# A change to a kernel

A Trainium2 kernel in Tile. Each change is traced through the code before it is run; then its result is given, and at the end why.

## The inputs

From the reference program:

~~~python
D_MODEL = 1024
BATCH = 1
SEQ = 512
DEPTH = 1
HG_HEADS = 4
HG_DK = 128
HG_DV = 128
HG_WIDTH = HG_HEADS * HG_DK
HG_CHUNK = 64
DA_HEADS = 4
DA_HEAD = 64
DA_VDIM = 2 * DA_HEAD
DA_QK_WIDTH = DA_HEADS * 2 * DA_HEAD
DA_WIDTH = DA_HEADS * DA_VDIM
Q_BLOCK = 128
ROPE_THETA = 10000.0
N_GROUPS = 4
EXPERTS_PER_GROUP = 8
N_EXPERTS = N_GROUPS * EXPERTS_PER_GROUP
TOP_K = 2
D_FF_EXPERT = 512
MOE_BLOCK = 128
EPS = 1e-6
IN_COLS = 4 * HG_WIDTH + 2 * DA_QK_WIDTH + DA_WIDTH + 2 * D_MODEL
N_MEM = 256
RMS_EPS = 1e-6
RW_HEADS = 8
RW_HEAD_DIM = 64
RW_WIDTH = RW_HEADS * RW_HEAD_DIM
RW_DECAY_LORA = 64
RW_AAA_LORA = 64
RW_GATE_LORA = 128
RW_GN_EPS = 64e-5
DSA_HEADS = 8
DSA_HEAD_DIM = 64
DSA_WIDTH = DSA_HEADS * DSA_HEAD_DIM
DSA_KV_RANK = 128
IDX_HEADS = 4
IDX_DIM = 64
IDX_TOPK_MAX = 256
X_HEADS = 4
X_HEAD_DIM = 256
X_WIDTH = X_HEADS * X_HEAD_DIM
N_EXPERTS_2 = N_GROUPS * EXPERTS_PER_GROUP
TOP_K_INNER = 2
D_EXPERT = 512
MOE_BLOCK_2 = 256
RW_COLS = sum(RW_SIZES)
def setup_inputs(seed=0):
    out = dict(first_inputs(seed))
    for name, value in second_inputs(seed + 1).items():
        if name != "x":
            out[name + "_2"] = value
    return out
def setup_inputs(seed=0):
    import zlib
    import numpy as np
    out = dict(_drawn_inputs(seed))
    spreads = {}
    factors = {'rw_w2_2': 5.525,
     'rw_a0_2': 3.102,
     'rw_k_k_2': 4.039,
     'rw_k_a_2': 3.235,
     'rw_ln_w_2': 3.67,
     'rw_ln_b_2': 5.35,
     'kv_norm_2': 5.374,
     'b_gate_2': 8.0,
     'norm_cross_2': 6.153,
     'norm_mem_2': 7.185,
     'b_router_g_2': 50.6,
     'b_router_e_2': 31.152,
     'norm_final_2': 7.755,
     'norm_ffn_2': 8.0}
    for name, (base, spread) in spreads.items():
        noise = np.random.default_rng([zlib.crc32(name.encode()), seed]).standard_normal(out[name].shape)
        drawn = base * np.exp(spread * noise) if base else spread * noise
        out[name] = jnp.asarray(drawn.astype(out[name].dtype))
    for name, factor in factors.items():
        out[name] = (out[name] * factor).astype(out[name].dtype)
    return out
~~~

## The kernel

This version passes the check below. Parts that the changes do not touch are left out, as marked.

~~~python
from contextlib import ExitStack
import itertools
import math
import numpy as np
import concourse.bass as bass
import concourse.tile as tile
from concourse import mybir
import concourse._compat as _compat
def _quiet(msg, *args, **kwargs):
    pass
_compat.warn_once_per_call_stack = _quiet
_compat.log.warn_once_per_call_stack = _quiet
# ... lines 13 to 16 left out
F32 = mybir.dt.float32
# ... lines 18 to 35 left out
def _blocks256(w, n_list):
# ... lines 37 to 39 left out
    return a if n == 8 else [np.concatenate(a[i:i + 2], axis=1) for i in range(0, len(a), 2)]
def _cols(v):
    return v.reshape(-1, 128).T
def _router(g, wg, we, bg, be):
    w = np.concatenate([g[wg][0], g[we][0]], axis=1)
    w = np.ascontiguousarray(w.reshape(8, 128, 36).transpose(1, 0, 2).reshape(128, 288))
    return w, np.concatenate([g[bg][0], g[be][0]]).reshape(1, 36)
def _experts(w1, w3, w2):
    out = np.empty((32, 6, 128, 4, 512), np.float32)
# ... lines 49 to 54 left out
class Pack:
    def __init__(self):
        self.parts, self.at, self.n = [], {}, 0
    def add(self, name, a):
        self.at[name] = (self.n, a.shape[1])
        self.n += a.shape[1]
        self.parts.append(a)
    def array(self):
        return np.ascontiguousarray(np.concatenate(self.parts, axis=1), dtype=np.float32)
def prep(inp):
    g = {k: np.asarray(v) for k, v in inp.items()}
    A = {}
    A["x"] = np.ascontiguousarray(g["x"].reshape(4, 128, D))
# ... lines 68 to 73 left out
    A["wd1"] = np.stack(s)
# ... lines 75 to 85 left out
    sw = lambda v: np.concatenate([v[32:], v[:32]])
    A["rows1"] = np.concatenate([qn, kn, sw(qn), sw(kn), g["da_lambda"][0].reshape(-1)]).reshape(1, -1)
    w = g["w_in_2"][0]
    misc = np.concatenate([w[:, 1536:1792], w[:, 2432:2688]], axis=1)
    s = _blocks(misc, [0])
    ck = np.concatenate([w[:, 2688:2756], np.zeros((D, 60), np.float32), w[:, 2304:2432]], axis=1)
# ... lines 92 to 99 left out
    A["wd2"] = np.stack(s)
# ... lines 101 to 106 left out
        p2.add(nm, _cols(g[nm][0]))
    p2.add("rw_r_k_2", _cols(g["rw_r_k_2"][0].reshape(-1)))
    A["cols2"] = p2.array()
    A["rows2"] = np.concatenate([g["kv_norm_2"][0], g["norm_final_2"]]).reshape(1, -1)
    A["mem"] = np.ascontiguousarray(g["mem_2"].reshape(2, 128, D))
    A["lora"] = np.concatenate([g["rw_w2_2"][0], g["rw_a2_2"][0]], axis=0)
    A["g2"] = np.ascontiguousarray(g["rw_g2_2"][0])
    A["wukv"] = np.ascontiguousarray(np.concatenate([g[n][0].reshape(128, 512) for n in ("w_uk_2", "w_uv_2")], axis=1))
    pos = np.arange(T, dtype=np.float32)
    inv = (10000.0 ** (-np.arange(32, dtype=np.float32) / 32)).astype(np.float32)
    ang = pos[:, None] * inv[None, :]
    cs = np.cos(ang).astype(np.float32)
    sn = np.sin(ang).astype(np.float32)
    rope = np.concatenate([cs, cs, -sn, sn], axis=1)
    A["rope"] = np.ascontiguousarray(rope.reshape(4, 128, 128).transpose(1, 0, 2).reshape(128, 512))
    c = Pack()
    c.add("ident", np.eye(128, dtype=np.float32))
    i64 = np.arange(64)
    c.add("inc64", np.tile((i64[None, :] >= i64[:, None]).astype(np.float32), (2, 1)))
    i = np.arange(128)
    c.add("negdiag", np.where(i[None, :] <= i[:, None], 0.0, NEG).astype(np.float32))
    cm = Pack()
    cm.add("iota", np.tile(np.arange(256, dtype=np.float32)[None], (128, 1)))
    cm.add("tri", (i[:, None] < i[None, :]).astype(np.float32))
    cm.add("pidx", i[:, None].astype(np.float32))
    cm.add("m64", np.tile(64.0 * np.arange(1, 8, dtype=np.float32)[None], (128, 1)))
    A["consts"] = c.array()
    A["constsm"] = cm.array()
    c2 = Pack()
# ... lines 136 to 141 stand in the diff
class Net:
    def __init__(self, tc, ins, out, at, dump=None):
        self.tc, self.nc, self.I, self.out, self.at = tc, tc.nc, ins, out, at
        self.dump = dump or {}
        self.es = ExitStack()
        self.pinned, self.late, self.moe_pool = False, None, None
        self.todo, self.ready, self.cur, self.rest, self.bufs = [], [], [], [], {}
        self.banks("a0", "a1", "a2", "a3")
    def d(self, name, ap):
        if name in self.dump:
            self.nc.gpsimd.dma_start(self.dump[name], ap)
    def split(self, hi, lo, src, scale=None, lo_eng=None):
        self.nc.scalar.activation(hi, src, AF.Copy)
        (lo_eng or self.nc.vector).tensor_sub(lo, src, hi.bitcast(F32))
    def mm3(self, out, l, r, start, stop):
        mm = self.mm
        mm(out, l[0], r[0], start=start, stop=False)
        mm(out, l[0], r[1], start=False, stop=False)
        mm(out, l[1], r[0], start=False, stop=stop)
    def pin(self, i):
        if self.pinned:
            self.tc.keep_in_program_order(i)
    def mm(self, *a, **k):
        self.pin(self.nc.tensor.matmul(*a, **k))
    def persistent(self):
        tc, nc, es = self.tc, self.nc, self.es
        self.P = es.enter_context(tc.tile_pool(name="persist", bufs=1))
        self.ps = es.enter_context(tc.tile_pool(name="ps", bufs=1, space=PSUM))
        P = self.P
# ... lines 171 to 178 left out
    def c(self, name):
        o, n = self.at["consts"][name]
        return self.cst[:, o:o + n]
# ... lines 182 to 185 left out
    def col(self, t, table, name):
        o, n = self.at[table][name]
        return t[:, o:o + n]
    def bank(self, tag, shape=(128, 512), bufs=1, dt=F32):
        if tag == "a":
            self.nbank = (self.nbank + 1) % len(self.bset)
            tag, bufs = self.bset[self.nbank], 1
        return self.ps.tile(list(shape), dt, name="ps_" + tag, tag=tag, bufs=bufs)
# ... lines 194 to 208 left out
        self._square(vector, junk, self.acc[:, t, i * 512:(i + 1) * 512], self.nq[:, i, t:t + 1])
    def sqrt_table(self):
        self.tc.keep_in_program_order(self.nc.scalar.activation(self.nq[:, 2, 0:1], self.eps, AF.Sqrt))
    def row_scale(self):
        nc, nq = self.nc, self.nq
        with self.tc.high_priority():
            nc.vector.tensor_add(nq[:, 2, :], nq[:, 0, :], nq[:, 1, :])
            nc.scalar.activation(nq[:, 2, :], nq[:, 2, :], AF.Sqrt, scale=1.0 / D, bias=self.eps)
            nc.vector.reciprocal(self.r, nq[:, 2, :])
    def _norm4(self, outs):
        with self.tc.high_priority():
            for t in range(4):
                r = self.r[:, t:t + 1]
                if t == 1:
                    self.nc.scalar.activation(outs[t], self.acc[:, t, :], AF.Copy, scale=r)
                else:
                    self.nc.vector.tensor_scalar(outs[t], self.acc[:, t, :], r, None, op0=ALU.mult)
    def _norm_tp(self, xs, gain, hi, lo):
        nc = self.nc
        w = len(xs) * 128
        banks = [self.bank(c + str(i)) for c in "da" for i in range(4)]
        for t, x in enumerate(xs):
            for k, b in enumerate(banks):
                nc.tensor.transpose(b[:, t * 128:(t + 1) * 128], x[:, k * 128:(k + 1) * 128], self.c("ident"))
        for k, b in enumerate(banks):
            nc.scalar.activation(hi[:, k, :w], b[:, :w], AF.Copy, scale=gain[:, k:k + 1])
            nc.vector.scalar_tensor_tensor(lo[:, k, :w], b[:, :w], gain[:, k:k + 1], hi[:, k, :w].bitcast(F32),
                                           op0=ALU.mult, op1=ALU.subtract)
    def tok_sums(self, b, sq, c, ind):
# ... lines 238 to 254 stand in the diff
        t = pool.tile([128, k, 512], F32, name="wslot", tag=tag, bufs=self.bufs.get((pool, tag)))
        src = src.rearrange("p (k n) -> p k n", k=k)
        self.nc.sync.dma_start(t[:, :, :n], src[:, :, :n])
        if n:
            self.rest.append((t[:, :, n:], src[:, :, n:]))
        return t
    def plan(self, items, first, turn):
        assert not self.todo
        self.todo = [x if isinstance(x, tuple) else (x, None) for x in items]
        self.where = itertools.chain(first, itertools.cycle(turn))
    def ahead(self, n):
        while self.todo and len(self.ready) < n:
            pool, tag = next(self.where)
            pool = {"late": self.late, "moe": self.moe_pool}.get(pool, pool)
            src, c = self.todo.pop(0)
            self.ready.append(self.wslot(src, pool, tag, c))
            if not self.todo:
                for t, src in self.rest:
                    self.nc.sync.dma_start(t, src)
                self.rest = []
    def next(self):
        self.ahead(1)
        return self.ready.pop(0)
    def row(self):
        if not self.cur:
            t = self.next()
            self.cur = [t[:, k, :] for k in range(t.shape[1])]
        return self.cur.pop(0)
    def dense(self, *a, **k):
        for _ in self.dense_steps(*a, **k):
# ... lines 285 to 319 left out
    def dense1(self, rings, late):
        tc, nc, I = self.tc, self.nc, self.I
# ... lines 322 to 324 left out
        B = ex.enter_context(tc.tile_pool(name="d1b", bufs=1, side="right"))
        wk = es.enter_context(tc.tile_pool(name="d1w", bufs=1))
        self.plan(halves(I["wd1"], 0, 27), [], [(es.enter_context(tc.tile_pool(name="ring1", bufs=2)), "wslot")])
        k4 = lambda shape: B.tile(shape, F32, name="k4", bufs=2)
        k2 = lambda shape: wk.tile(shape, F32, name="k2", bufs=3)
        k3 = lambda shape: B.tile(shape, F32, name="k3", bufs=4)
# ... lines 331 to 333 left out
        for t in range(4):
            nc.sync.dma_start(xin[:, t, :], I["x"][t])
        nc.scalar.dma_start(self.c("ident"), I["consts"][:, 0:128])
        o, n = self.at["cols2"]["norm_mem_2"]
        self.nmem = A.tile([128, 8], F32, name="nmem")
        nc.gpsimd.dma_start(self.nmem, I["cols2"][:, o:o + n])
        n = sum(v[1] for v in self.at["cols1"].values())
        cols = A.tile([128, n], F32, name="cols1")
        nc.scalar.dma_start(cols, I["cols1"])
        col = lambda nm: self.col(cols, "cols1", nm)
        ident = self.c("ident")
# ... lines 345 to 349 left out
        self._norm_tp([xin[:, t, :] for t in range(4)], col("norm_mix"), hT[0], hT[1])
# ... lines 351 to 357 left out
        for t in range(2):
            nc.sync.dma_start(mn[:, t, :], I["mem"][t])
        tmp = big("gt3", (128, 2048))
        rows = tmp[:, 0:512]
        r1 = I["rows1"]
        nc.sync.dma_start(rows, bass.AP(tensor=r1.tensor, offset=r1.offset, ap=[[0, 128], [1, 512]]))
        rope = tmp[:, 512:1024].rearrange("p (t n) -> p t n", t=4)
        nc.sync.dma_start(rope, I["rope"].rearrange("p (t n) -> p t n", t=4))
        lb = A.tile([128, 6, 4], F32, name="lb")
        o, n = self.at["cols1"]["hg_lb0"]
        nc.sync.dma_start(lb[:, 4:6, :], I["cols1"][:, o:o + 2 * n].rearrange("p (a n) -> p a n", a=2))
        nc.sync.dma_start(self.cst[:, 128:], I["consts"][:, 128:])
        for t in range(2):
            self._norm_tile(mn[:, t, :], mn[:, t, :], wk, junk=mT[:, 4 * t:4 * t + 4, :].rearrange("p k n -> p (k n)"))
        for k in range(8):
            b = self.bank("a", (128, 256))
            for t in range(2):
                nc.tensor.transpose(b[:, t * 128:(t + 1) * 128], mn[:, t, k * 128:(k + 1) * 128], ident)
# ... lines 376 to 380 left out
        g4 = rows[:, 0:256].rearrange("p (s i d) -> p s i d", s=2, i=2)
        for i in range(2):
            nc.gpsimd.tensor_mul(cc[:, :, i, :], rope[:, :, 0:64], g4[:, 0, i][:, None, :].broadcast_to([128, 4, 64]))
            nc.gpsimd.tensor_mul(sx[:, :, i, :], rope[:, :, 64:128], g4[:, 1, i][:, None, :].broadcast_to([128, 4, 64]))
        lm = A.tile([128, 8], F32, name="lm")
        lt = k2([128, 2, 64])
        l4 = rows[:, 256:512].rearrange("p (a b d) -> p a b d", a=2, b=2)
# ... lines 388 to 403 left out
        nc.vector.tensor_scalar(gh[:, 0:1], col("hg_out_norm"), 0.5, None, op0=ALU.mult)
        nc.vector.tensor_scalar(gh[:, 1:2], col("da_out_norm"), 1.0 - (0.8 - 0.6 * math.exp(0.0)), None, op0=ALU.mult)
# ... lines 406 to 410 left out
        nc.vector.tensor_copy(idb, ident)
# ... lines 412 to 420 left out
        for t in range(4):
            nv = raw[:, t, :].rearrange("p (i h d) -> p i h d", i=2, h=8)
            nc.vector.tensor_mul(nv, nv, rr[:, t][:, :, :, None].broadcast_to([128, 2, 8, 64]))
            a = k4([128, 2, 8, 64])
            bt = k4([128, 2, 8, 64])
            for i in range(2):
                nc.vector.tensor_mul(a[:, i], nv[:, i], cc[:, t, i][:, None, :].broadcast_to([128, 8, 64]))
                for s in range(2):
                    d0 = slice(s * 32, s * 32 + 32)
                    d1 = slice(32 - s * 32, 64 - s * 32)
                    nc.gpsimd.tensor_mul(bt[:, i, :, d0], nv[:, i, :, d1],
                                         sx[:, t, i, d0][:, None, :].broadcast_to([128, 8, 32]))
            nc.vector.tensor_add(a, a, bt)
            for i in range(2):
                b = self.bank("a")
                for h in range(4):
                    nc.tensor.transpose(b[:, h * 128:(h + 1) * 128],
                                        a[:, i, 2 * h:2 * h + 2, :].rearrange("p h d -> p (h d)"), ident)
                nc.scalar.activation(qkT[:, i, :, t * 128:(t + 1) * 128], b.rearrange("p (h n) -> p h n", h=4), AF.Copy)
        for h in range(4):
            vh = dv[:, :, h * 128:(h + 1) * 128]
            aT = B.tile([128, 4, 512], F32, name="aT", bufs=2)
            for i in range(4):
# ... lines 444 to 447 left out
                for m in range(2):
                    r = slice(m * 64, (m + 1) * 64)
                    b = self.bank("a%d" % m)
                    nc.tensor.matmul(b[:, :n], qkT[r, 0, h, qs], qkT[r, 1, h, :n], start=True, stop=False)
                    nc.tensor.matmul(b[:, qs], idb, dgn, start=False, stop=True)
                    nc.vector.reduce_max(st[:, m:m + 1], b[:, :n], axis=AX.X)
                    nc.vector.tensor_scalar(st[:, 2 + m:3 + m], st[:, m:m + 1], -0.125, None, op0=ALU.mult)
                    pe = k3([128, 512])
                    nc.scalar.activation(pe[:, :n], b[:, :n], AF.Exp, scale=0.125, bias=st[:, 2 + m:3 + m],
                                         accum_out=st[:, 4 + m:5 + m])
                    ps.append(pe)
                nc.vector.reciprocal(st[:, 6:8], st[:, 4:6])
                nc.vector.tensor_scalar(ps[1][:, :n], ps[1][:, :n], st[:, 7:8], nlam, op0=ALU.mult, op1=ALU.mult)
                nc.vector.scalar_tensor_tensor(ps[0][:, :n], ps[0][:, :n], st[:, 6:7], ps[1][:, :n],
                                               op0=ALU.mult, op1=ALU.add)
                b = self.bank("a2")
                for j in range(i + 1):
                    nc.tensor.transpose(b[:, j * 128:(j + 1) * 128], ps[0][:, j * 128:(j + 1) * 128], ident)
                nc.scalar.activation(aT[:, :i + 1, qs], b[:, :n].rearrange("p (j q) -> p j q", q=128), AF.Copy)
            b = self.bank("a2")
            for j in range(4):
                nc.tensor.matmul(b[:, j * 128:], vh[:, j, :], aT[:, j, j * 128:], start=(j == 0), stop=(j == 3))
            nc.scalar.activation(vh, b.rearrange("p (j n) -> p j n", j=4), AF.Copy)
        self.banks("a0", "a1", "a2")
        yd = big("C", (128, 2, 4, 512), F32R)
        vv = lambda h: dv[:, :, h * 128:(h + 1) * 128]
        r = A.tile([128, 4, 8], F32, name="onr", bufs=2)
        b = self.bank("a", (128, 4, 8))
        for h in range(4):
            sq = k3([128, 512])
            nc.scalar.activation(sq.rearrange("p (j n) -> p j n", j=4), vv(h), AF.Square)
            self.tok_sums(b, sq, 2 * h, one2)
# ... lines 480 to 486 stand in the diff
            self.split(yd[:, 0, h, :], yd[:, 1, h, :], o)
        th = big("D")
        dense(8, hT, "T", lambda j, b: nc.scalar.activation(th[:, j, :], b, AF.Tanh, scale=0.5))
        hq = big("E")
        dense(8, hT, "T", lambda j, b: nc.scalar.activation(hq[:, j, :], b, AF.Copy))
        hv = big("F")
        dense(8, hT, "N", lambda j, b: nc.scalar.activation(hv[:, j, :], b, AF.Copy))
        self.banks("a3")
        bb = big("G")
        for h in range(4):
            nc.vector.tensor_scalar(th[:, h, :], th[:, h, :], lb[:, 1, h:h + 1], lb[:, 2, h:h + 1],
                                    op0=ALU.mult, op1=ALU.add)
        nc.scalar.activation(bb, th, AF.Ln)
        nc.vector.tensor_scalar(th, th, -1.0, 1.0, op0=ALU.mult, op1=ALU.add)
        kk = th
        reset = self.reset(k2([128, 512]))
        for h in range(4):
            nc.vector.tensor_tensor_scan(bb[:, h, :], reset, bb[:, h, :], 0.0, op0=ALU.mult, op1=ALU.add)
        b5 = bb.rearrange("p h (c t) -> p h c t", t=64)
        av = self.acc.rearrange("p t n -> p (t n)")
        qrel = av[:, :2048].rearrange("p (h t) -> p h t", h=4)
        krel = av[:, 2048:].rearrange("p (h t) -> p h t", h=4)
        eend = A.tile([128, 4, 8], F32, name="eend")
        nc.scalar.activation(eend, b5[:, :, :, 63], AF.Exp)
        for h in range(4):
            v4 = lambda t: t.rearrange("p (c t) -> p c t", t=64)
            bh = b5[:, h]
            dr = k2([128, 512])
            de = k2([128, 512])
            nc.vector.tensor_tensor(v4(dr), bh, bh[:, :, 31:32].broadcast_to([128, 8, 64]), op=ALU.subtract)
            nc.vector.tensor_tensor(v4(de), bh, bh[:, :, 63:64].broadcast_to([128, 8, 64]), op=ALU.subtract)
# ... lines 518 to 531 left out
        for m in range(4):
# ... lines 533 to 539 left out
            nc.vector.tensor_mul(sc, b, self.c("inc64")[:, None, :].broadcast_to([128, 4, 64]))
            b = self.bank("a", (128, 4, 128))
            for h in range(4):
                nc.tensor.transpose(b[:, h, :], kend[:, h, tok], ident)
            ke = k2([128, 4, 128])
            nc.scalar.activation(ke, b, AF.Copy)
            for p in range(2):
                r = slice(p * 64, (p + 1) * 64)
                c = slice(m * 128 + p * 64, m * 128 + p * 64 + 64)
                So = S
                if 2 * m + p < 7:
                    bk = self.bank("a", (128, 4, 128))
                    for h in range(4):
                        nc.tensor.matmul(bk[:, h, :], ke[r, h, :], hv[r, m, h * 128:(h + 1) * 128], start=True, stop=True)
                    S = B.tile([128, 4, 128], F32, name="hgS", bufs=2)
                    for h in range(4):
                        nc.vector.scalar_tensor_tensor(S[:, h, :], So[:, h, :], eend[:, h, 2 * m + p:2 * m + p + 1],
                                                       bk[:, h, :], op0=ALU.mult, op1=ALU.add)
                bo = self.bank("a", (128, 4, 64))
                for h in range(4):
                    vh = hv[r, m, h * 128:(h + 1) * 128]
                    nc.tensor.matmul(bo[:, h, :], vh, sc[r, h, :], start=True, stop=False)
                    nc.tensor.matmul(bo[:, h, :], So[:, h, :], qe[:, h, c], start=False, stop=True)
                nc.scalar.activation(oT[:, :, c], bo, AF.Copy)
        self.d("o_hgT", oT)
        def out_norm(o, gcol, out):
            r = A.tile([128, 4, 8], F32, name="onr", bufs=2)
            b = self.bank("a", (128, 4, 8))
            for h in range(4):
                sq = k2([128, 512])
                nc.scalar.activation(sq, o(h), AF.Square)
                self.tok_sums(b, sq, 2 * h, one2)
# ... lines 572 to 578 stand in the diff
        def gate(i):
            gt[i] = big("gt%d" % i)
            dense(8, hT, "T", lambda j, b: nc.scalar.activation(gt[i][:, j, :], b, AF.Tanh, scale=0.5))
        for i in range(4):
            gate(i)
        yh = [big("D", dt=F32R), big("E", dt=F32R)]
        def ev_og(j, b):
            s = k2([128, 512])
            nc.scalar.activation(s, b, AF.Tanh, scale=0.5)
            nc.vector.scalar_tensor_tensor(s, s, 1.0, b, op0=ALU.add, op1=ALU.mult)
            nc.gpsimd.tensor_mul(s, s, oT[:, j, :])
            self.split(yh[0][:, j, :], yh[1][:, j, :], s)
        dense(8, hT, "T", ev_og)
        mx = [A.tile([128, 8, 512], F32R, name="hT%d" % i, tag="hT%d" % i) for i in range(2)]
        ydp = (yd[:, 0], yd[:, 1])
        for i in range(2):
            def ev_da(j, b, i=i):
                g = gt[2 + i][:, j, :]
                nc.vector.scalar_tensor_tensor(g, g, 1.0, b, op0=ALU.add, op1=ALU.mult)
            dense(4, ydp, "T", ev_da)
        for i in range(2):
            def ev_hg(j, b, i=i):
                c = 4 * i + j
                t = k2([128, 512])
                nc.vector.scalar_tensor_tensor(t, gt[i][:, j, :], 1.0, b, op0=ALU.add, op1=ALU.mult)
                nc.gpsimd.tensor_add(t, t, gt[2 + i][:, j, :])
                nc.scalar.activation(mx[0][:, c, :], t, AF.Copy, scale=0.5)
                nc.vector.scalar_tensor_tensor(mx[1][:, c, :], t, 0.5, mx[0][:, c, :].bitcast(F32),
                                               op0=ALU.mult, op1=ALU.subtract)
            dense(4, yh, "T", ev_hg)
        for t in range(4):
            nc.scalar.dma_start(self.acc[:, t, :], I["x"][t])
        ex.close()
        self.ahead(2)
        rings([I["wd1"][j] for j in range(27, 30)])
# ... lines 614 to 621 left out
    def route_load(self, pool, wr_d, br_d, gain_d):
# ... lines 623 to 631 left out
        nc.scalar.dma_start(self.cm, self.I["constsm"])
        nc.scalar.dma_start(self.br, bass.AP(tensor=br_d.tensor, offset=br_d.offset, ap=[[0, 128], [1, 36]]))
        self.oneb = pool.tile([128, 128], BF, name="oneb")
        nc.vector.memset(self.oneb, 1.0)
        nc.vector.tensor_tensor(self.wr, self.wr, self.gain[:, :, None].broadcast_to([128, 8, 36]), op=ALU.mult)
    def warm(self, tag, n, x):
        b = self.bank(tag, (128, 64))
        for _ in range(n):
            self.mm(b, self.oneb, x[:, 0:64], start=True, stop=True)
    def route_half(self, i, tmp):
# ... lines 642 to 647 left out
        for t in range(4):
            b = self.bank("a")
            for k in range(4):
                c = i * 512 + k * 128
                nc.tensor.transpose(b[:, k * 128:(k + 1) * 128], self.acc[:, t, c:c + 128], self.c("ident"))
# ... lines 653 to 672 left out
    def moe(self, W, ring, memory=False, after=None):
        tc, nc = self.tc, self.nc
        es = ExitStack()
        L = es.enter_context(tc.tile_pool(name="moe", bufs=1))
        self.moe_pool = es.enter_context(tc.tile_pool(name="ringm", bufs=NM))
        acc, cm, br, rs, lps, gain = self.acc, self.cm, self.br, self.rs, self.lps, self.gain
        cget = lambda nm: self.col(cm, "constsm", nm)
        ident, iota, pidx = self.c("ident"), cget("iota"), cget("pidx")
# ... lines 681 to 712 left out
        ge = L.tile([128, 4, 4], F32, name="ge")
        nc.vector.tensor_tensor(ge, iota[:, None, 0:4].broadcast_to([128, 4, 4]),
                                mf[:, :, 0:1].broadcast_to([128, 4, 4]), op=ALU.is_equal)
        nc.vector.tensor_scalar(ge, ge, -1.0, 1.0e30, op0=ALU.add, op1=ALU.mult)
        em = L.tile([128, 4, 32], F32, name="em")
        nc.vector.tensor_tensor(em.rearrange("p t (g e) -> p t g e", g=4),
                                lg[:, :, 4:36].rearrange("p t (g e) -> p t g e", g=4),
                                ge[:, :, :, None].broadcast_to([128, 4, 4, 8]), op=ALU.add)
# ... lines 721 to 724 left out
        M = L.tile([128, 4, 2, 32], F32, name="M", tag="s1")
        nc.vector.tensor_tensor(M, iota[:, None, None, 0:32].broadcast_to([128, 4, 2, 32]),
                                mf[:, :, 0:2][:, :, :, None].broadcast_to([128, 4, 2, 32]), op=ALU.is_equal)
# ... lines 728 to 738 left out
        nc.vector.tensor_tensor(mt, M, rps[:, 0:4, None, :].broadcast_to([128, 4, 2, 32]), op=ALU.mult)
# ... lines 740 to 743 left out
        nc.vector.tensor_tensor(q7, rk[:, 0].rearrange("p t j -> p (t j)")[:, :, None].broadcast_to([128, 8, 7]),
                                m64[:, None, :].broadcast_to([128, 8, 7]), op=ALU.is_ge)
# ... lines 746 to 753 left out
        def weights():
            g2 = L.tile([128, 4, 4], F32, name="ge2")
            nc.vector.tensor_tensor(g2, lg[:, :, 0:4], mv[:, 0, :, 0:1].broadcast_to([128, 4, 4]), op=ALU.subtract)
# ... lines 757 to 766 left out
            nc.vector.tensor_tensor(mt, M, G[:, :, :, None].broadcast_to([128, 4, 2, 32]), op=ALU.mult)
# ... lines 768 to 799 left out
        def turned(s1):
            b = self.bank("d2", (128, 4, 128))
            for f in range(4):
                self.pin(nc.tensor.transpose(b[:, f, :], s1[:, f * 128:(f + 1) * 128], ident))
# ... lines 804 to 836 left out
        def extra():
# ... lines 838 to 840 left out
            with tc.For_i(0, n):
# ... lines 842 to 868 left out
                for _ in scatter(scat(sid), y, square):
# ... lines 870 to 876 left out
        def keys_values():
# ... lines 878 to 890 left out
            for v in range(2):
                for i in range(2):
                    banks = [self.bank("a") for _ in range(2)]
# ... lines 894 to 919 left out
        def blocks():
            ex = L.tile([128, 4, 32], F32, name="ex")
            e7 = L.tile([128, 32, 16], F32, name="e7", tag="oh")
            nc.vector.tensor_tensor(e7[:, :, 0:7], cnt[:, :, None].broadcast_to([128, 32, 7]),
                                    m64[:, None, :].broadcast_to([128, 32, 7]), op=ALU.is_gt)
# ... lines 925 to 930 left out
            nc.vector.tensor_tensor(e8, i16[:, :, None].broadcast_to([128, 16, 32]),
                                    ex[:, 2, None, :].broadcast_to([128, 16, 32]), op=ALU.is_ge)
            nc.vector.reduce_sum(xt[:, 0, :], e8, axis=AX.X)
            nc.vector.tensor_tensor(e8, e8, ex[:, 0, None, :].broadcast_to([128, 16, 32]), op=ALU.mult)
# ... lines 935 to 968 left out
        for p in range(16):
# ... lines 970 to 978 left out
            hs = [half(0), half(1)]
            s1 = up(xgb[q], (p % 2) * 128, hs, last)
            units = []
            if p == 0:
                weights()
                for j in range(2):
                    b = self.bank("a")
                    for t in range(4):
                        self.pin(nc.tensor.transpose(b[:, t * 128:(t + 1) * 128],
                                                     key[:, t, j:j + 1].to_broadcast([128, 128]), ident))
# ... lines 989 to 997 left out
            if not units:
                for _ in range(4):
                    next(steps, None)
            hT = turned(s1)
            for _ in steps:
# ... lines 1003 to 1008 left out
            y = down(hT, hs, gcs[p], last)
# ... lines 1010 to 1017 left out
            if p == KVP - 1 and memory:
                for _ in steps:
# ... lines 1020 to 1023 left out
        for _ in steps:
# ... lines 1025 to 1032 left out
    def dense2(self):
        tc, nc, I = self.tc, self.nc, self.I
        es = ExitStack()
        A = es.enter_context(tc.tile_pool(name="d2a", bufs=1))
        wk = es.enter_context(tc.tile_pool(name="d2w", bufs=1))
        self.plan(halves(I["wd2"], 0, 27), [], [(es.enter_context(tc.tile_pool(name="ring2", bufs=2)), "wslot")])
        k2 = lambda shape, dt=F32: wk.tile(shape, dt, name="k2", bufs=4)
        k3 = lambda shape, dt=F32: wk.tile(shape, dt, name="k3", bufs=3)
        big = lambda tag, shape=(128, 4, 512), dt=F32: A.tile(list(shape), dt, name=tag, tag=tag)
        dense = lambda nk, act, mode, evac, pre="d", pool=(): self.dense(nk, act, mode, evac, wk, split_bufs=3, pre=pre, pool=pool)
        ident = self.c("ident")
        n = sum(v[1] for v in self.at["cols2"].values())
        cols = A.tile([128, n], F32, name="cols2")
        nc.scalar.dma_start(cols, I["cols2"])
        col = lambda nm: self.col(cols, "cols2", nm)
        X4 = big("X4", (128, 2048))
        bd64, mgram = A.tile([128, 128], F32, name="bd64"), X4[:, 1856:1984]
        nc.scalar.dma_start(bd64, self.col(I["consts2"], "consts2", "bd64"))
        nc.scalar.dma_start(mgram, self.col(I["consts2"], "consts2", "mgram"))
# ... lines 1052 to 1054 left out
        self._norm_tp([xn[:, t, :] for t in range(4)], col("norm_mix_2"), hT[0], hT[1])
# ... lines 1056 to 1058 left out
        nc.scalar.dma_start(lora, I["lora"])
        kvn = X4[:, 1600:1728]
        r2 = I["rows2"]
        nc.gpsimd.dma_start(kvn, bass.AP(tensor=r2.tensor, offset=r2.offset, ap=[[0, 128], [1, 128]]))
        cc = X4[:, 1984:2030]
        omu, hw0, ha0, oka, hbg, hka = cc[:, 0:14], cc[:, 14:18], cc[:, 18:22], cc[:, 22:26], cc[:, 26:42], cc[:, 42:46]
        nc.vector.tensor_scalar(omu, col("shift_mu_2"), -1.0, 1.0, op0=ALU.mult, op1=ALU.add)
        nc.vector.tensor_scalar(hw0, col("rw_w0_2"), 0.5, None, op0=ALU.mult)
        nc.vector.tensor_scalar(ha0, col("rw_a0_2"), 0.5, None, op0=ALU.mult)
        nc.vector.tensor_scalar(hka, col("rw_k_a_2"), 0.5, None, op0=ALU.mult)
        nc.vector.tensor_scalar(oka, hka, -1.0, 1.0, op0=ALU.mult, op1=ALU.add)
        nc.vector.tensor_scalar(hbg, col("b_gate_2"), 0.5, None, op0=ALU.mult)
        mu = col("shift_mu_2")
        def shifted(dst, b, j):
            nc.scalar.activation(dst, b, AF.Copy, scale=omu[:, j:j + 1])
            nc.vector.scalar_tensor_tensor(dst[:, 1:512], b[:, 0:511], mu[:, j:j + 1], dst[:, 1:512],
                                           op0=ALU.mult, op1=ALU.add)
        D1 = big("pT", (128, 2048))
        qix = D1[:, 0:1024].rearrange("p (h t) -> p h t", h=2)
        kix = D1[:, 1024:1536]
        ckw = D1[:, 1536:2048].rearrange("p (t n) -> p t n", t=4)
        xw = big("xw", (128, 512))
        xg = A.tile([128, 512], F32, name="xg")
        def ev_misc(j, b):
            if j < 2:
                shifted((xw, xg)[j], b, 12 + j)
            else:
                nc.scalar.activation(qix[:, j - 2, :], b, AF.Copy)
        dense(8, hT, "T", ev_misc)
        rr, kr, vr = big("r"), big("k"), big("v")
        dense(8, hT, "T", lambda j, b: shifted(kr[:, j, :], b, 4 + j))
        AR = self.acc.rearrange("p t n -> p (t n)").rearrange("p (q c s n) -> p q c s n", q=4, c=8, s=2)
        BK = big("X2", (128, 4, 8, 2, 64))
        v4 = lambda t: t.rearrange("p (c t) -> p c t", t=64)
        v5 = lambda t: t.rearrange("p (m u t) -> p m u t", u=2, t=64)
        B3 = BK.rearrange("p q (m u) s n -> p q m (u s) n", u=2)
        kx, bx = B3[:, :, :, 0:4:3, :], B3[:, :, :, 1:3, :]
        hs = A.tile([128, 4, 8], F32, name="hs")
        pair = bd64[:, 0:128:64]
        bn = self.bank("a", (128, 4, 8))
        for p in range(4):
            sq = k2([128, 512])
            nc.scalar.activation(sq, kr[:, p, :], AF.Square, scale=col("rw_k_k_2")[:, p:p + 1])
            self.tok_sums(bn, sq, 2 * p, pair)
# ... lines 1103 to 1108 stand in the diff
        Pc = A.tile([128, 4, 8], F32, name="Pc")
        tmp = big("GG1", (128, 4, 2, 512))
        reset = self.reset(k3([128, 512]))
        for p in range(4):
            pc = slice(p * 128, (p + 1) * 128)
            b = self.bank("a")
            nc.tensor.matmul(b, lora[0:64, pc], xw[0:64], start=True, stop=True)
            ld = tmp[:, p, 0]
            nc.scalar.activation(ld, b, AF.Tanh, scale=0.5, bias=hw0[:, p:p + 1])
            b = self.bank("a")
            nc.tensor.matmul(b, lora[64:128, pc], xw[64:128], start=True, stop=True)
            th = tmp[:, p, 1]
            nc.scalar.activation(th, b, AF.Tanh, scale=0.5, bias=ha0[:, p:p + 1])
            nc.gpsimd.tensor_scalar(ld, ld, hc, hc, op0=ALU.mult, op1=ALU.add)
            cum = k2([128, 512])
            nc.vector.tensor_tensor_scan(cum, reset, ld, 0.0, op0=ALU.mult, op1=ALU.add)
            nc.vector.tensor_sub(ld, cum, ld)
# ... lines 1126 to 1132 stand in the diff
            nc.vector.scalar_tensor_tensor(bx[:, p], v5(th), 1.0, kkn.rearrange("p (m u) n -> p m u n", u=2),
                                           op0=ALU.add, op1=ALU.mult)
            nc.vector.scalar_tensor_tensor(kkn, kkn, -2.0, v4(ld), op0=ALU.mult, op1=ALU.mult)
            nc.gpsimd.tensor_mul(bx[:, p], bx[:, p], v5(cum))
            nc.vector.tensor_scalar(th, th, hka[:, p:p + 1], oka[:, p:p + 1], op0=ALU.mult, op1=ALU.add)
            nc.vector.tensor_mul(kr[:, p, :], th, kr[:, p, :])
            nc.vector.tensor_mul(kx[:, p], v5(kr[:, p, :]), v5(cum))
        nc.vector.tensor_copy(Pc, AR[:, :, :, 1, 63])
        GG = [big("GG%d" % j, (128, 4, 8, 128)) for j in range(2)]
        sysd = self.dram.tile([128, 32, 32], F32, name="sysd")
        def gram(m, x):
            bs = [self.bank("a", (128, 2, 4, 64)) for _ in range(2)]
            for u in range(2):
                c = 2 * m + u
                for q in range(4):
                    for hp in range(2):
                        r = slice(hp * 64, hp * 64 + 64)
                        for s in range(2):
                            nc.tensor.matmul(bs[hp][s * 64:s * 64 + 64, u, q, :], BK[r, q, c, s, :], AR[r, q, c, x, :],
                                             start=True, stop=True)
            y = slice(x * 64, x * 64 + 64)
            for hp in range(2):
                gv = GG[m // 2][:, m % 2 * 2:m % 2 * 2 + 2].rearrange("p c (q e) n -> p c q e n", e=2)[:, :, :, hp, y]
                nc.vector.tensor_tensor(gv, bs[hp], mgram[:, None, None, y].broadcast_to([128, 2, 4, 64]), op=ALU.mult)
        for m in range(4):
            gram(m, 0)
        for u in range(2):
            for e in range(2):
                p0 = (1 - u) * 64 + e * 32
# ... lines 1162 to 1169 left out
        for u in range(31):
# ... lines 1171 to 1173 left out
            nc.vector.tensor_tensor(tv, Lsy[:, u, u + 1:32, None].broadcast_to(sh),
                                    Xs[:, 0, u, None, 0:u + 1].broadcast_to(sh), op=ALU.mult)
# ... lines 1176 to 1183 left out
        for p in range(4):
# ... lines 1185 to 1187 left out
            nc.vector.scalar_tensor_tensor(rk, rr[:, p, :], col("rw_r_k_2")[:, p:p + 1], kr[:, p, :],
                                           op0=ALU.mult, op1=ALU.mult)
            b = self.bank("a", (128, 4, 128))
            for m in range(4):
                nc.tensor.transpose(b[:, m, :], vr[:, p, m * 128:(m + 1) * 128], ident)
# ... lines 1193 to 1201 left out
        for p in range(4):
            for j in range(2):
                sp = k2([128, 4, 128])
                nc.vector.tensor_tensor(sp, BK[:, p, 4 * j:4 * j + 4].rearrange("p c s n -> p c (s n)"),
                                        Pc[:, p, 4 * j:4 * j + 4, None].broadcast_to([128, 4, 128]), op=ALU.mult)
                b = self.bank("a", (128, 4, 128))
                for i in range(4):
                    nc.tensor.transpose(b[:, i, :], sp[:, i, :], ident)
                nc.scalar.activation(BKt[j][:, :, p * 128:(p + 1) * 128], b, AF.Copy)
        wix = A.tile([128, 4, 4], F32, name="wix")
        lT, wT = X4[:, 0:512], X4[64:68, 512:1024]
# ... lines 1213 to 1221 left out
        for t in range(4):
            nc.tensor.transpose(b[:, t * 128:(t + 1) * 128], lT[:, t * 128:(t + 1) * 128], ident)
        nc.scalar.activation(ckw.rearrange("p t n -> p (t n)"), b, AF.Copy)
        b = self.bank("a", (128, 4, 4))
        for t in range(4):
            nc.tensor.transpose(b[:, t, :], wT[:, t * 128:(t + 1) * 128], ident[64:68, 64:68])
        nc.scalar.activation(wix, b, AF.Copy)
        dgn = X4[:, 1728:1792].bitcast(BF)
        nc.vector.tensor_copy(dgn, self.c("negdiag"))
        idb = X4[:, 1792:1856].bitcast(BF)
        nc.vector.tensor_copy(idb, ident)
        cN = X4[:, 0:512].rearrange("p (t n) -> p t n", t=4)
        cT = X4[:, 512:1024]
        bias = X4[:, 1024:1600].bitcast(BF)
        bo = {1: 0, 2: 256, 3: 640}
        scs = [None, wk.tile([128, 256], F32, name="sc1", tag="tm"), big("xw", (128, 512)), big("lora", (128, 512))]
        def scores():
            for i in range(1, 4):
                n = (i + 1) * 128
                sc = scs[i]
                for h in range(4):
# ... lines 1243 to 1245 left out
                    rl = k3([128, 512])
# ... lines 1247 to 1254 left out
        def select():
            for i in range(1, 4):
# ... lines 1257 to 1260 left out
                for _ in range(16):
# ... lines 1262 to 1281 left out
        def some(it, n):
            for _ in range(n):
# ... lines 1284 to 1303 left out
        for _ in scores():
# ... lines 1305 to 1314 left out
        for _ in query:
            pass
        cs = A.tile([128, 2, 4], F32, name="cs")
        sq = k3([128, 512])
# ... lines 1319 to 1325 left out
        for t in range(4):
            nc.tensor.transpose(b[:, t * 128:(t + 1) * 128], cN[:, t, :], ident)
# ... lines 1328 to 1338 left out
        for c in range(8):
# ... lines 1340 to 1360 left out
            if c < 7:
                if c:
                    for e in range(2):
                        x = slice(e * 64, e * 64 + 64)
                        nc.gpsimd.tensor_tensor(Sn[x, :, x], So[x, :, x], Pc[x, :, c:c + 1].broadcast_to([64, 4, 64]),
# ... lines 1366 to 1378 left out
                self.mm(o, VU[:, c, h * 64:(h + 1) * 64], Gc[:, h, 64:128], start=(h < 2), stop=False,
                                 skip_group_check=True)
            if c:
                for q in range(4):
                    self.mm(yp[:, q, :], So[:, q, :], AR[:, q, c, 1, :], start=False, stop=False,
                                     skip_group_check=True)
            nc.scalar.activation(AR[:, :, c, 1, :], yp, AF.Copy)
            some(others, 1)
            some(select, 6)
        self.pinned = False
        for _ in select:
            pass
        w3 = big("VU", (128, 3584))
        g2w, wuk, wuv = w3[:, 0:512], w3[:, 512:1024], w3[:, 1024:1536]
        nc.scalar.dma_start(g2w, I["g2"])
        nc.scalar.dma_start(w3[:, 512:1536], I["wukv"])
        ya = [big("r", dt=F32R), big("k", dt=F32R)]
        e64 = A.tile([128, 1], F32, name="e64")
        nc.vector.memset(e64, 64e-5)
        gs = A.tile([128, 4, 8], F32, name="gs", tag="hs")
        for p in range(4):
            b = self.bank("a")
            nc.tensor.matmul(b, bd64, AR[:, p, :, 1, :], start=True, stop=True)
            nc.vector.scalar_tensor_tensor(AR[:, p, :, 1, :], v4(b), -1.0 / 64, AR[:, p, :, 1, :], op0=ALU.mult, op1=ALU.add)
        bn = self.bank("a", (128, 4, 8))
        for p in range(4):
            sq = k2([128, 512])
            nc.scalar.activation(v4(sq), AR[:, p, :, 1, :], AF.Square)
# ... lines 1407 to 1414 stand in the diff
            nc.vector.scalar_tensor_tensor(rn, rn, col("rw_ln_b_2")[:, p:p + 1], vr[:, p, :], op0=ALU.add, op1=ALU.add)
            b = self.bank("a")
            nc.tensor.matmul(b, g2w[:, p * 128:(p + 1) * 128], xg, start=True, stop=True)
            nc.vector.tensor_mul(rn, rn, b)
            self.d("y_a_%d" % p, rn)
            self.split(ya[0][:, p, :], ya[1][:, p, :], rn)
        for _ in others:
            pass
        KT, VV = w3[:, 1536:3584].rearrange("p (h n) -> p h n", h=4), Z.rearrange("p m h n -> p m (h n)")
        for j in range(4):
            c = slice(j * 128, (j + 1) * 128)
            b = self.bank(("d2", "a3")[j % 2])
            nc.tensor.matmul(b, wuk[:, c], cT, start=True, stop=True)
            nc.scalar.activation(KT[:, j, :], b, AF.Copy)
            b = self.bank(("d0", "d1")[j % 2])
            nc.tensor.matmul(b, cT[:, c], wuv, start=True, stop=True)
            nc.vector.tensor_copy(VV[:, j, :], b)
        pTs = big("GG1", (128, 2, 4, 512))
        turn = 0
        for p in range(4):
            bo_ = self.bank("d3")
            for i in range(4):
                n = (i + 1) * 128
                qs = slice(i * 128, n)
                sb = []
                for e in range(2):
                    r = slice(e * 64, e * 64 + 64)
                    b = self.bank(("d0", "d1", "a2")[(turn + e) % 3])
                    nc.tensor.matmul(b[:, :n], qT[r, p, qs], KT[r, p, :n], start=True, stop=False)
                    sb.append(b)
                for e, b in enumerate(sb):
# ... lines 1446 to 1449 left out
                    pe = k3([128, 512])
# ... lines 1451 to 1454 left out
                    for j in range(i + 1):
                        nc.tensor.transpose(b[:, j * 128:(j + 1) * 128], pe[:, j * 128:(j + 1) * 128], ident)
# ... lines 1457 to 1500 left out
    def cross(self, rings, late):
        tc, nc, I = self.tc, self.nc, self.I
        es = ExitStack()
        A = es.enter_context(tc.tile_pool(name="xa", bufs=1))
        rings([I["wd2"][j] for j in range(35, 43)])
        ex = ExitStack()
        B = ex.enter_context(tc.tile_pool(name="xb", bufs=1, side="right"))
        k2 = lambda shape: A.tile(shape, F32, name="k2", bufs=4)
        ident = self.c("ident")
        n = sum(v[1] for v in self.at["cols2"].values())
        cols = A.tile([128, n], F32, name="cols2")
        nc.scalar.dma_start(cols, I["cols2"])
        col = lambda nm: self.col(cols, "cols2", nm)
# ... lines 1514 to 1516 left out
        self._norm_tp(xn, col("norm_cross_2"), hT[0], hT[1])
        oT = []
        self.ahead(2)
        for i in range(2):
# ... lines 1521 to 1530 left out
            for h in range(2):
                pT = [B.tile([128, 2, 512], F32R, name="xpT%d" % x, bufs=1) for x in range(2)]
                for g in range(2):
# ... lines 1534 to 1546 left out
                    nc.vector.tensor_tensor(pe, pe, st[:, 3, :, None].broadcast_to([128, 2, 256]), op=ALU.mult)
                    b = self.bank("a1", (128, 2, 256))
                    for u in range(2):
                        for j in range(2):
                            nc.tensor.transpose(b[:, j, u * 128:(u + 1) * 128], pe[:, u, j * 128:(j + 1) * 128], ident)
# ... lines 1552 to 1569 left out
    def final_gain(self, space):
        self.gf = space.rearrange("p k n -> p (k n)")[:, 0:D]
        r2 = self.I["rows2"]
        self.nc.sync.dma_start(self.gf, bass.AP(tensor=r2.tensor, offset=r2.offset + 128, ap=[[0, 128], [1, D]]))
    def final(self):
        tc, nc, I = self.tc, self.nc, self.I
# ... lines 1576 to 1586 left out
def net(tc, I, out, at, dump=None):
    N = Net(tc, I, out, at, dump)
    N.persistent()
    def rings(es, n, table, name, first, mid=[]):
        pre = es.enter_context(tc.tile_pool(name="route", bufs=1, side="right"))
        o, w = at[table][name]
        N.route_load(pre, I["wr%d" % n], I["br%d" % n], I[table][:, o:o + w])
        x, y = [(es.enter_context(tc.tile_pool(name="ring" + c, bufs=b, side="right")), "wslot")
                for c, b in (("x", 2), ("y", NRING))]
        w = N.pairs(I["wm%d" % n])
# ... lines 1597 to 1611 left out
    N.dense1(lambda first: rings(es, 1, "cols1", "norm_moe", first, [I["wd2"][j] for j in range(27, 35)]),
             lambda: late(es))
    N.d("x1", N.acc)
    N.moe(I["wm1"], r.pop(), True)
# ... lines 1616 to 1623 left out
    N.moe(I["wm2"], r.pop(), after=N.final_gain)
# ... lines 1625 to 1628 left out
_NAMES = ["x", "wd1", "wr1", "br1", "wm1", "cols1", "rows1", "rope", "consts", "constsm", "consts2",
          "wd2", "wr2", "br2", "wm2", "cols2", "rows2", "mem", "lora", "g2", "wukv"]
def kernel(**inputs):
# ... lines 1632 to 1636 left out
    I = {}
    arrays = {}
    for name in _NAMES:
        a = np.ascontiguousarray(A[name])
        arrays["in_%s_dram" % name] = a
        I[name] = nc.dram_tensor("in_%s_dram" % name, a.shape, mybir.dt.from_np(a.dtype), kind="ExternalInput").ap()
    out = nc.dram_tensor("out_0_dram", (4, 128, D), F32, kind="ExternalOutput").ap()
    with tile.TileContext(nc, schedule_with_timeline_sim=True) as tc:
        net(tc, I, out, at)
    r = _run(nc, [arrays], core_ids=[0])
    return r.results[0]["out_0_dram"].reshape(1, T, D)
~~~

## The check

Each version is built for the chip and then run in the instruction-level simulator with its race detector on. The run must end, and the outputs must be finite and agree with the reference within bounds. A version can fail by a data race, a semaphore race, a deadlock, NaN or inf, wrong values, a read of memory that it has not written, or a refusal by the build. The simulator fills memory that was never written with NaN and refuses most reads of bytes that still belong to an earlier tile. Tile gives a tile its slot at its first write; tiles of one tag take their slots in the order in which the code first writes them, while other ready work may be reordered; a deadlock over slots is found when the kernel is built.

## Change 1, to the kernel above

~~~diff
--- before.py
+++ after.py
@@ -136,6 +136,7 @@
     c2.add("bd64", np.kron(np.eye(2, dtype=np.float32), np.ones((64, 64), np.float32)))
     m = np.concatenate([i64[None, :] > i64[:, None], i64[None, :] >= i64[:, None]], axis=1).astype(np.float32)
     c2.add("mgram", np.tile(m, (2, 1)))
+    c2.add("heads", np.kron(np.eye(128, 8, dtype=np.float32), np.ones((1, 64), np.float32)))
     A["consts2"] = c2.array()
     A["_at"] = {"cols1": p.at, "cols2": p2.at, "consts": c.at, "consts2": c2.at, "constsm": cm.at}
     return A
@@ -238,17 +239,20 @@
         g = ind.shape[1]
         for t in range(4):
             self.nc.tensor.matmul(b[:, t, c:c + g], sq[:, t * 128:(t + 1) * 128], ind, start=True, stop=True)
-    def tok_spread(self, r, c, g):
+    def head_rows(self, r, out):
+        b = self.bank("a", (128, 4, 128))
+        for t in range(4):
+            self.nc.tensor.transpose(b[0:8, t, :], r[:, t, :], self.c("ident"))
+        self.nc.scalar.activation(out.rearrange("p (t n) -> p t n", t=4), b[0:8], AF.Copy)
+        return out
+    def pair_spread(self, rows, e, p):
         b = self.bank("a")
-        for t in range(4):
-            for i in range(g):
-                w = 128 // g
-                o = b[i * w:(i + 1) * w, t * 128:(t + 1) * 128]
-                x = r[:, t, c + i:c + i + 1].to_broadcast([128, w])
-                if i == 0:
-                    self.nc.tensor.transpose(o, x, self.c("ident"))
-                else:
-                    self.nc.tensor.matmul(o, x, self.c("ident"), start=True, stop=True)
+        self.nc.tensor.matmul(b, e[:, p * 128:(p + 1) * 128], rows, start=True, stop=True)
+        return b
+    def tok_spread(self, r, c):
+        b = self.bank("a")
+        for t in range(4):
+            self.nc.tensor.transpose(b[:, t * 128:(t + 1) * 128], r[:, t, c:c + 1].to_broadcast([128, 128]), self.c("ident"))
         return b
     def wslot(self, src, pool, tag="wslot", n=None):
         k = src.shape[1] // 512
@@ -480,7 +484,7 @@
         nc.scalar.activation(r, b, AF.Sqrt, scale=1.0 / 128, bias=self.eps)
         nc.vector.reciprocal(r, r)
         for h in range(4):
-            b = self.tok_spread(r, 2 * h, 1)
+            b = self.tok_spread(r, 2 * h)
             o = k3([128, 512])
             nc.vector.scalar_tensor_tensor(o.rearrange("p (j n) -> p j n", j=4), vv(h), gh[:, 1:2],
                                            b.rearrange("p (j n) -> p j n", j=4), op0=ALU.mult, op1=ALU.mult)
@@ -572,7 +576,7 @@
             nc.scalar.activation(r, b, AF.Sqrt, scale=1.0 / 128, bias=self.eps)
             nc.vector.reciprocal(r, r)
             for h in range(4):
-                b = self.tok_spread(r, 2 * h, 1)
+                b = self.tok_spread(r, 2 * h)
                 nc.vector.scalar_tensor_tensor(out(h), o(h), gcol, b, op0=ALU.mult, op1=ALU.mult)
         out_norm(lambda h: oT[:, h, :], gh[:, 0:1], lambda h: oT[:, h, :])
         gt = {}
@@ -1103,6 +1107,10 @@
         nc.scalar.activation(hs, bn, AF.Sqrt)
         nc.vector.tensor_scalar(hs, hs, 1e-12, 2.0, op0=ALU.max, op1=ALU.mult)
         nc.vector.reciprocal(hs, hs)
+        heads = lambda t: nc.scalar.dma_start(t, self.col(I["consts2"], "consts2", "heads")[0:8])
+        he = X4[0:8, 512:1024]
+        heads(he)
+        hr = self.head_rows(hs, X4[0:8, 0:512])
         nc.scalar.activation(xw[0:64], xw[0:64], AF.Tanh)
         nc.scalar.activation(xg, xg, AF.Tanh, scale=0.5)
         hc = -0.5 * math.exp(-0.5)
@@ -1126,7 +1134,7 @@
             nc.scalar.activation(ld, ld, AF.Exp)
             nc.scalar.activation(AR[:, p, :, 1, :], v4(cum), AF.Exp)
             nc.scalar.activation(cum, cum, AF.Exp, scale=-1.0)
-            b = self.tok_spread(hs, 2 * p, 2)
+            b = self.pair_spread(hr, he, p)
             kkn = AR[:, p, :, 0, :]
             nc.vector.scalar_tensor_tensor(kkn, v4(kr[:, p, :]), col("rw_k_k_2")[:, p:p + 1], v4(b),
                                            op0=ALU.mult, op1=ALU.mult)
@@ -1407,8 +1415,11 @@
             self.tok_sums(bn, sq, 2 * p, pair)
         nc.scalar.activation(gs, bn, AF.Sqrt, scale=1.0 / 64, bias=e64)
         nc.vector.reciprocal(gs, gs)
+        gr, ge = [k3([128, 512])[0:8] for _ in range(2)]
+        heads(ge)
+        self.head_rows(gs, gr)
         for p in range(4):
-            b = self.tok_spread(gs, 2 * p, 2)
+            b = self.pair_spread(gr, ge, p)
             rn = k2([128, 512])
             nc.vector.scalar_tensor_tensor(v4(rn), AR[:, p, :, 1, :], col("rw_ln_w_2")[:, p:p + 1], v4(b),
                                            op0=ALU.mult, op1=ALU.mult)
~~~

### Trace

1. The diff, hunk by hunk.
 - `c2.add("heads", ...)` adds a third block to the DRAM table `consts2`.
 - `tok_spread` loses `g`; `head_rows` and `pair_spread` are new. Each takes one PSUM tile by `bank("a")`.
 - Two callers with `g = 1` (`vv` loop, `out_norm`) drop that argument.
 - First site in `dense2`: `heads` lambda, `he = X4[0:8, 512:1024]`, `hr` in `X4[0:8, 0:512]`; the p loop calls `pair_spread(hr, he, p)`.
 - Second site: `gr`, `ge` are two `k3` tiles cut to 8 partitions; the p loop calls `pair_spread(gr, ge, p)`.

2. Table block. `np.eye(128, 8)` is 128×8, and the kron with `ones((1, 64))` gives 128×512; row k < 8 holds ones in columns 64k..64k+63 and rows 8..127 are zero. `bd64` sits at 0..127, `mgram` at 128..255 (64 + 64 columns), `heads` at 256..767. `Pack.add` records the offset in `c2.at`, which reaches the code under `"consts2"`. The DRAM tensor takes its shape from `a.shape`, so it becomes 128×768. The existing blocks keep their offsets, and both printed loads go by name. `self.col(I["consts2"], ...)[0:8]` is [8, 512], matching both destinations.

3. `tok_spread` with one column. For old `g = 1`, `w = 128`, `i = 0`, and the output was `b[0:128, t*128:(t+1)*128]`, a transpose of `r[:, t, c]` broadcast to [128, 128]. The new body issues the same four transposes with t = 0..3. Both printed callers pass two arguments. Whether a caller in the omitted lines still passes three is not printed; the printed lines show none.

4. `head_rows` operands. `hs` and `gs` are [128, 4, 8], so `r[:, t, :]` is [128, 8]. The transpose is `in.T @ identity`: stationary K = 128, M = 8; moving identity [128, 128]; output [8, 128] in `b[0:8, t, :]`. Output partitions begin at 0, a legal column-tile start. The bank tile is 4×128 fp32 = 2048 bytes, one bank. Could the second transpose damage the first? The Trainium skill on PSUM says `first_mm` clears bits over the bank and quadrants and leaves the data. Nothing accumulates here, so t = 0's columns survive t = 3.

5. Evacuation. The ACT instruction reads `b[0:8]`, [8, 4, 128], all 4096 values just written, and writes `out` viewed as (8, 4, 128). ScalarE may read PSUM and write SBUF. Partitions 8..127 of the bank are not read. Tile inserts the wait between TensorE and ScalarE from the tile accesses.

6. `pair_spread` arithmetic. Stationary `e[:, p*128:(p+1)*128]` is [8, 128], moving `rows` is [8, 512], output [128, 512], one bank. Both operands start at partition 0 and are F32.
 - p = 0: output rows 0..63 take row 0, rows 64..127 take row 1.
 - p = 2: columns 256..383, hence rows 4 and 5.
 - p = 3: columns 384..511, hence rows 6 and 7.
 Old `tok_spread(hs, 2*p, 2)` put column 2p on partitions 0..63 and 2p+1 on 64..127. `tok_sums(bn, sq, 2*p, pair)` fills columns 2p and 2p+1, `pair` having two columns (0 and 64 of `bd64`). The free index is t*128 + token in both. Each sum has one product by 1.0 and seven finite zeros, since `reciprocal` acts on `hs` bounded below by the max with 1e-12 times 2; a tiny `hs` would give at most 5e11, and zero times it is still 0. For `gs` the bias `e64` keeps the root positive.

7. First site, does `X4` clash? `X4` is [128, 2048]. In use: `kvn` 1600..1727, `mgram` 1856..1983, `cc` 1984..2029. `he` takes 512..1023 and `hr` 0..511, partitions 0..7 only: no overlap with these. `lT` (0..511) and `wT` (partitions 64..67) are defined later than the p loop, and `cN`, `cT`, `bias` later still. Overwriting `lT` over `hr` is a write after read on one tile, which Tile orders from its access history. Omitted lines between the site and the loop's end are few; the loop's printed body writes `tmp`, `cum`, `AR`, `BK`, `kr`, not `X4`.

8. Is every byte of `he` and `hr` written first? The DMA on the ACT queue fills all 8×512 of `he`; the activation fills all 8×512 of `hr`. Matmuls read precisely these partitions. The DMA's completion is waited on by the matmul through Tile's semaphores. Replacing the loop's `hs` reads also leaves `hs` with an earlier last reader, and `gs` (tag `"hs"`) takes the slot later.

9. Bank rotation. At site one the loop takes three `"a"` tiles per trip as before; only `head_rows` adds one. Does it reuse `bn`'s bank unsafely? `bn` is read by the Sqrt that feeds `hs`, before the transposes depend on `hs`. Even with a single bank the order closes through data. At site two `bn` is likewise read by the Sqrt into `gs`. In the loop `b` from `pair_spread` is read by the multiply into `rn`, and the `g2w` matmul takes a new tile afterwards.

10. Second site, slots of `k3`. `bufs=3`; `gr` and `ge` are live across four trips. The printed loop allocates only `k2` (`rn`, four slots) per trip, so no third `k3` is forced while the two live. First writes are `ge` (DMA), then `gr` (activation), in code order; the allocation order is opposite, but slots go by first write. Could earlier holders block them? `reset` ended with the first p loop, `select` and `query` are exhausted. `others` is suspended; its body is not printed. If it holds one `k3`, two slots remain; if more, its reads may still go ahead of this block unless they depend on it. After the loop `gr` and `ge` have no readers, so the later `pe = k3` frees normally. No printed cycle appears.

11. Names. `heads` closes over `I` and `nc`, still bound at site two. `ge` and `gr` are local to `dense2`; `moe`'s `ge` is another function's.  No `he`, `hr`, `gr` is otherwise printed in `dense2`. Space: no new SBUF tile shape or tag, so no growth.

12. Weighing. Values, shapes and banks reproduce the old spread. The riskiest new access is the pair of `k3` tiles held over the second loop beside suspended `others`; it is covered by three slots against two live tiles, with only `k2` allocated in the loop. The `X4` scratch closes on `lT` being defined after the loop. The forecast is a pass, the residue lying in omitted lines.

Verdict before the run: it passes the check (chance of passing: 86 in 100).

### Result

The version passed the check. It also gave the right result on a Trainium2 chip.

## Why change 1 passed

A near version was refused by the build:

~~~text
AssertionError: matmul: the stationary operand (lhsT) lowers to [[320, 8], [1, 2], [0, 64]], which must be a [K, M] pattern with exactly one free dimension (got 3 dims including the partition dim); slice or rearrange lhsT so its free dims merge (the compiler back end: "RHS AP can only have one free dimension")
  line 1651, in kernel: net(tc, I, out, at)
  line 1625, in net: N.dense2()
  line 1134, in dense2: b = self.pair_spread(hr, p)
  line 250, in pair_spread: self.nc.tensor.matmul(b, e, rows, start=True, stop=True)
~~~

From that version to this one:

~~~diff
--- before.py
+++ after.py
@@ -137,4 +137,5 @@
     m = np.concatenate([i64[None, :] > i64[:, None], i64[None, :] >= i64[:, None]], axis=1).astype(np.float32)
     c2.add("mgram", np.tile(m, (2, 1)))
+    c2.add("heads", np.kron(np.eye(128, 8, dtype=np.float32), np.ones((1, 64), np.float32)))
     A["consts2"] = c2.array()
     A["_at"] = {"cols1": p.at, "cols2": p2.at, "consts": c.at, "consts2": c2.at, "constsm": cm.at}
@@ -245,8 +246,7 @@
         self.nc.scalar.activation(out.rearrange("p (t n) -> p t n", t=4), b[0:8], AF.Copy)
         return out
-    def pair_spread(self, rows, p):
+    def pair_spread(self, rows, e, p):
         b = self.bank("a")
-        e = self.c("ident")[0:8, 2 * p:2 * p + 2][:, :, None].broadcast_to([8, 2, 64])
-        self.nc.tensor.matmul(b, e, rows, start=True, stop=True)
+        self.nc.tensor.matmul(b, e[:, p * 128:(p + 1) * 128], rows, start=True, stop=True)
         return b
     def tok_spread(self, r, c):
@@ -1108,4 +1108,7 @@
         nc.vector.tensor_scalar(hs, hs, 1e-12, 2.0, op0=ALU.max, op1=ALU.mult)
         nc.vector.reciprocal(hs, hs)
+        heads = lambda t: nc.scalar.dma_start(t, self.col(I["consts2"], "consts2", "heads")[0:8])
+        he = X4[0:8, 512:1024]
+        heads(he)
         hr = self.head_rows(hs, X4[0:8, 0:512])
         nc.scalar.activation(xw[0:64], xw[0:64], AF.Tanh)
@@ -1132,5 +1135,5 @@
             nc.scalar.activation(AR[:, p, :, 1, :], v4(cum), AF.Exp)
             nc.scalar.activation(cum, cum, AF.Exp, scale=-1.0)
-            b = self.pair_spread(hr, p)
+            b = self.pair_spread(hr, he, p)
             kkn = AR[:, p, :, 0, :]
             nc.vector.scalar_tensor_tensor(kkn, v4(kr[:, p, :]), col("rw_k_k_2")[:, p:p + 1], v4(b),
@@ -1413,7 +1416,9 @@
         nc.scalar.activation(gs, bn, AF.Sqrt, scale=1.0 / 64, bias=e64)
         nc.vector.reciprocal(gs, gs)
-        gr = self.head_rows(gs, k3([128, 512])[0:8])
+        gr, ge = [k3([128, 512])[0:8] for _ in range(2)]
+        heads(ge)
+        self.head_rows(gs, gr)
         for p in range(4):
-            b = self.pair_spread(gr, p)
+            b = self.pair_spread(gr, ge, p)
             rn = k2([128, 512])
             nc.vector.scalar_tensor_tensor(v4(rn), AR[:, p, :, 1, :], col("rw_ln_w_2")[:, p:p + 1], v4(b),
~~~

The place most likely to break was the stationary operand of the new spreading matmul. The near version built it from the identity: `self.c("ident")[0:8, 2 * p:2 * p + 2][:, :, None].broadcast_to([8, 2, 64])`. The build refused this: it lowers to `[[320, 8], [1, 2], [0, 64]]`, two free dimensions, and the message states that lhsT must have exactly one. Steps 1 and 0 cannot merge. That rule comes from the message.

The passing version stores the repeated ones in DRAM as `heads`, a kron of `np.eye(128, 8)` with 64 ones. It loads eight rows and passes `e[:, p * 128:(p + 1) * 128]`: 8 partitions, 128 contiguous columns, one free dimension. Row k is one in columns 64k to 64k+63, so trip p selects rows 2p and 2p+1, as the removed `tok_spread(hs, 2 * p, 2)` did.

The added table then needs a place and a writer at both sites: `heads(he)` fills `X4[0:8, 512:1024]`, and `heads(ge)` fills the first 8 partitions of a `k3` tile before the matmuls read them. The simulator check passed, and the chip gave the right result.

The trace in hindsight. The forecast was right. Step 6 covers the deciding operand, finding [8, 128] at partition 0, but does not name the one-free-dimension rule; the slice meets it all the same. One slip: step 7 says that omitted lines between the first site and the loop's end "are few", but there are none: the kernel text and the diff print them all, and apart from `he` and `hr` none writes `X4`. Step 10's "no third `k3` is forced while the two live" holds for the printed loop, which allocates only `k2`; the step grants that suspended `others`, not printed, may hold one. The count of three slots against two tiles is right, but the holders rest on left-out lines, as do step 3's other callers. The pass settles these doubts for the simulator's check: no deadlock over `k3`, no stale `X4` read. Step 9's claim that data order protects `bn` agrees with the printed Sqrt and reciprocal.

To carry over. When a matmul's stationary operand is built by a broadcast view, write out its lowered dimensions and check that the free ones merge into one; a table stored expanded meets the rule by a plain column slice.
